# A change to a kernel

A Trainium2 kernel in raw Bass. Each change is traced through the code before it is run; then its result is given, and at the end why.

## The inputs

From the reference program:

~~~python
D_MODEL = 1024
BATCH = 1
SEQ = 256
DEPTH = 2
GRID_W = 64
CTX_LEN = 256
LN_EPS = 1e-5
D_CONV = 512
CONV_WIDTH = 31
N_Q_HEADS = 8
N_KV_HEADS = 2
HEAD_DIM = 64
WINDOW = 128
BLOCK = 128
ROPE_BASE = 10000.0
D_ATTN = N_Q_HEADS * HEAD_DIM
D_KV = N_KV_HEADS * HEAD_DIM
N_MLSTM_HEADS = 4
MLSTM_HEAD_DIM = 128
D_MLSTM = N_MLSTM_HEADS * MLSTM_HEAD_DIM
CHUNK = 64
N_GATE_COLS = 2 * 2 * N_MLSTM_HEADS
N_BRANCHES = 3
IN_SPLITS = (2 * D_CONV, D_ATTN, D_KV, D_KV, D_MLSTM, D_MLSTM, D_MLSTM, D_MLSTM, N_GATE_COLS, N_BRANCHES * D_MODEL)
D_IN = 2 * D_CONV + D_ATTN + 2 * D_KV + 4 * D_MLSTM + N_GATE_COLS + N_BRANCHES * D_MODEL
N_EXPERTS = 16
N_GROUPS = 4
EXPERTS_PER_GROUP = N_EXPERTS // N_GROUPS
TOP_K = 2
D_EXPERT = 512
kernel_name = "hybrid_conv_swa_mlstm_moe_dit"
_drawn_inputs = setup_inputs
def setup_inputs(seed: int = 0) -> dict:
    key = jax.random.key(seed)
    ks = iter(jax.random.split(key, 40))
    f32 = jnp.float32
    def nrm(shape, scale):
        return jax.random.normal(next(ks), shape, f32) * scale
    D = D_MODEL
    beta = (8.0 * DEPTH) ** -0.25
    f_bias = jnp.linspace(3.0, 6.0, N_MLSTM_HEADS, dtype=f32)
    ig_b = nrm((DEPTH, 2, N_MLSTM_HEADS), 0.1)
    fg_b = f_bias + nrm((DEPTH, 2, N_MLSTM_HEADS), 0.1)
    return {
        "x": nrm((BATCH, SEQ, D), 1.0),
        "c": nrm((BATCH, D), 1.0),
        "ctx": nrm((BATCH, CTX_LEN, D), 1.0),
        "c_ctx": nrm((D,), 1.0),
        "ln_in_g": 1.0 + nrm((D,), 0.02),
        "ln_in_b": nrm((D,), 0.02),
        "w_router": nrm((D, N_EXPERTS), D ** -0.5),
        "b_router": nrm((N_EXPERTS,), 0.01),
        "w_mod": nrm((DEPTH, D, 6 * D), D ** -0.5),
        "b_mod": nrm((DEPTH, 6 * D), 0.02),
        "w_in": nrm((DEPTH, D, D_IN), D ** -0.5),
        "conv_w": nrm((DEPTH, CONV_WIDTH, D_CONV), CONV_WIDTH ** -0.5),
        "conv_b": nrm((DEPTH, D_CONV), 0.02),
        "conv_ln_g": 1.0 + nrm((DEPTH, D_CONV), 0.02),
        "conv_ln_b": nrm((DEPTH, D_CONV), 0.02),
        "w_a_out": nrm((DEPTH, D_CONV, D), D_CONV ** -0.5),
        "attn_sink": nrm((DEPTH, N_Q_HEADS), 0.5),
        "w_b_out": nrm((DEPTH, D_ATTN, D), D_ATTN ** -0.5),
        "mlstm_gate_b": jnp.stack([ig_b, fg_b], axis=2),
        "mlstm_norm_g": 1.0 + nrm((DEPTH, D_MLSTM), 0.02),
        "w_c_out": nrm((DEPTH, D_MLSTM, D), D_MLSTM ** -0.5),
        "w_out": nrm((DEPTH, D, D), beta * D ** -0.5),
        "ln1_g": 1.0 + nrm((DEPTH, D), 0.02),
        "ln1_b": nrm((DEPTH, D), 0.02),
        "moe_w_gu": nrm((DEPTH, N_EXPERTS, D, 2 * D_EXPERT), D ** -0.5),
        "moe_w_dn": nrm((DEPTH, N_EXPERTS, D_EXPERT, D), beta * D_EXPERT ** -0.5),
        "ln2_g": 1.0 + nrm((DEPTH, D), 0.02),
        "ln2_b": nrm((DEPTH, D), 0.02),
    }
def setup_inputs(seed=0):
    import zlib
    import numpy as np
    out = dict(_drawn_inputs(seed))
    spreads = {}
    factors = {'conv_b': 6.042,
     'conv_ln_g': 7.382,
     'conv_ln_b': 8.0,
     'attn_sink': 22.82,
     'mlstm_norm_g': 7.351}
    for name, (base, spread) in spreads.items():
        noise = np.random.default_rng([zlib.crc32(name.encode()), seed]).standard_normal(out[name].shape)
        drawn = base * np.exp(spread * noise) if base else spread * noise
        out[name] = __import__('jax').numpy.asarray(drawn.astype(out[name].dtype))
    for name, factor in factors.items():
        out[name] = (out[name] * factor).astype(out[name].dtype)
    return out
~~~

## The kernel

This version passes the check below. Parts that the changes do not touch are left out, as marked.

~~~python
from contextlib import ExitStack
import numpy as np
import concourse.bass as bass
from concourse import mybir
F32 = mybir.dt.float32
ALU = mybir.AluOpType
ACT = mybir.ActivationFunctionType
AX_X = mybir.AxisListType.X
P = 128
D = 1024
KD = D // P
DEPTH = 2
# ... lines 13 to 33 left out
CAP = P // 4
QUAD = P // CAP
NX = KD + FT
NP = NX // 2
# ... lines 38 to 68 left out
SUMMED_HALVES = [x for g in SUMMED_GROUPS for x in MOD_HALVES[g]]
N_QUARTERS = 2 * len(SUMMED_HALVES)
SUMS = [(x, c) for x in SUMMED_UNITS for c in range(2 if x in BOTH_STREAMS else 1)]
SUM_BATCH = 4
# ... lines 73 to 118 left out
        last = (SPREAD_KEPT[layer] * (group + 1) - 1, KD - 1)
# ... lines 120 to 146 left out
def blocks(layer):
    tokens = token_tiles(layer) * P
    return (TOP_K * tokens - NE) // CAP + NE
STAGES = [
    ["constants", "yab0", "yab1", "values", "uT0", "uT1", "arena0", "arena1", "told", "rows"],
# ... lines 152 to 157 left out
    return STAGES[layer][n % len(STAGES[layer])]
def stage_fills(layer, n):
    name, fills = stage_of(layer, n), 0
    for l in range(layer + 1):
# ... lines 162 to 167 stand in the diff
        return []
    if layer == 0:
        return [(p, 0), (p, 1)] if b % QUAD == 2 else []
    return [(p, b % QUAD - 1)] if b % QUAD in (1, 2) else []
def block_quads(layer):
    return (blocks(layer) + QUAD - 1) // QUAD
NORM_TILES = [TT] + [token_tiles(l) for l in range(DEPTH) for which in range(2)]
# ... lines 175 to 184 left out
def on_scalar(which, h, k, tiles):
    if which:
# ... lines 187 to 210 left out
        nt = token_tiles(l)
# ... lines 212 to 262 left out
    for key in order:
# ... lines 264 to 269 left out
def route_constants():
# ... lines 271 to 276 left out
    rows = [np.stack([token + 1, 2 * token + c + 1, 0 * token], 2).reshape(P, 3 * TT) for c in range(2)]
# ... lines 278 to 306 left out
def build(nc, a, out):
    order, place = psum_order()
    with ExitStack() as ctx:
        def sb(name, shape):
            return ctx.enter_context(nc.sbuf_tensor(name, shape, F32))
        H = sb("H", [P, TT, D])
# ... lines 313 to 315 left out
        N_PAD = CT * 2 * (S_LAT + 2 * PAD)
        upad_extra = sb("upad_extra", [P, N_PAD + D])
        upad = upad_extra[:, 0:N_PAD].rearrange("p (a b c) -> p a b c", a=CT, b=2)
        extra = upad_extra[:, N_PAD:N_PAD + D]
# ... lines 320 to 333 left out
        before = consts[:, 1, 2 * S_LAT + 3 * P:2 * S_LAT + 4 * P]
        ident = sb("ident", [P, P])
# ... lines 336 to 356 left out
        st = sb("st", [P, TT, 12])
        mv = sb("mv", [P, TT, 2])
# ... lines 359 to 387 left out
        n_blocks = [blocks(l) for l in range(DEPTH)]
# ... lines 389 to 408 left out
        in_place = routing[:, 0:2 * TT * CAP].rearrange("p (c t r) -> p c t r", c=2, t=TT)
        o = 2 * TT * CAP
# ... lines 411 to 433 left out
        route_row = mqk[:, 7, 0:MAX_BLOCKS + 1 + S_LAT + 6 * TT + 1 + MAX_BLOCKS + QUAD * TT - 1]
        o = MAX_BLOCKS + 1
        block_from, latent_row = route_row[:, 0:o], route_row[:, o:o + S_LAT]
        place_row, place_in_block = latent_row[:, 0:P], latent_row[:, 0:CAP]
        o += S_LAT
        r_told = route_row[:, o:o + 6 * TT].rearrange("p (c t s) -> p c t s", c=2, s=3)
        o += 6 * TT
        quarter_row, block_ids, block_ends = route_row[:, o:o + 1], route_row[:, o + 1:o + 1 + MAX_BLOCKS], route_row[:, o + 1 + MAX_BLOCKS:]
        x_blk = convT[:, :, :].rearrange("p a b -> p (a b)").rearrange("p (u d) -> p u d", u=2)
# ... lines 443 to 449 stand in the diff
        hT_blk = v_tok[:, 0:2, :]
        values = mv_tok[:, :, :, :].rearrange("p a b c -> p (a b c)")
        staging = {f"{name}{x}": buf[:, 4 * x:4 * x + 4, :].rearrange("p a b -> p (a b)")
                   for name, buf in (("yab", yab), ("uT", uT), ("arena", arena)) for x in range(2)}
        staging["values"] = values[:, 0:2 * D]
        staging["context"] = H[:, 2:4, :].rearrange("p a b -> p (a b)")
# ... lines 456 to 460 left out
        staging["rows"] = upad_extra[:, N_PAD - D:N_PAD + D]
        ln_rows = mo_tok[:, :, :, :].rearrange("p a b c -> p (a b c)")
        ln_g, ln_b = ln_rows[:, 0:D], ln_rows[:, D:2 * D]
        def ln_rows_of(w):
            return (ln_g, ln_b) if w % 2 == 0 else g_rows
        g_rows = [qkT[:, 4:6, :].rearrange("p a b -> p (a b)"),
# ... lines 467 to 480 left out
        sum_bufs = [extra[:, 0:512], extra[:, 512:1024], qkT[:, 4, :], qkT[:, 5, :]]
# ... lines 482 to 492 left out
        def sem(name):
            return ctx.enter_context(nc.semaphore(name))
# ... lines 495 to 504 left out
        rows_used = sem("ln_rows_used")
# ... lines 506 to 511 left out
        ln_var, ln_std = sem("ln_var"), sem("ln_std")
# ... lines 513 to 534 left out
        down_drained = sem("block_down_drained")
# ... lines 536 to 539 left out
        w_used = [sem(f"expert_pair_used{x}") for x in range(NP)]
        up_ready, down_ready = w_used[KD // 2 - 1], w_used[NP - 1]
        quad_loaded = [sem(f"quad_tokens_loaded{u}") for u in range(2)]
        us_stored = [sem(f"token_rows_stored{t}") for t in range(TT)]
# ... lines 544 to 549 stand in the diff
        def bank(*key):
            return psum[place[key][0]]
        def wait_ready(eng, *key):
            eng.wait_ge(ready[place[key][0]], place[key][1] + 1)
# ... lines 554 to 556 left out
        def wait_drained(eng, *key):
            eng.wait_ge(drained[place[key][0]], place[key][1] + 1)
# ... lines 559 to 570 left out
        def drained_of(*key):
            return drained[place[key][0]]
        pairs_done = [0, len(attention_pairs(0))]
        blk_base = [sum(n_blocks[:l]) for l in range(DEPTH)]
# ... lines 575 to 577 left out
        def down_bank(l, b):
            return psum[D_BANK[0 if l else b % 2]][:, 0:2 * P]
# ... lines 580 to 583 left out
        def token_bank(t, q):
            return psum[QUAD + q][:, t * 2 * P:(t + 1) * 2 * P]
# ... lines 586 to 691 left out
        def _(sp):
            def load(key):
# ... lines 694 to 696 left out
                if kind == "mod":
                    u, half = key[2:]
# ... lines 699 to 724 left out
                for dst, src in pairs:
                    sp.dma_start(dst, src).then_inc(loaded[s], 16)
# ... lines 727 to 740 left out
            def wait_stage_free(l, name):
# ... lines 742 to 759 left out
                elif name == "gain":
                    wait_ready(sp, "table", l)
                    sp.wait_ge(rows_used, 2 * l + 2)
                elif name == "bias":
                    sp.wait_ge(rows_used, 2 * l + 2)
# ... lines 765 to 794 left out
            for dst, src in first_small:
                sp.dma_start(dst, src).then_inc(c_rows_loaded, 16)
# ... lines 797 to 811 left out
            for t in range(2):
                sp.wait_ge(h_ready, sum(NORM_TILES) - 1 + t)
                sp.dma_start(out[0, t * P:(t + 1) * P, :], H[:, t, :]).then_inc(out_sent, 16)
# ... lines 815 to 820 left out
        def _(pool):
            def load_norm_rows(w):
                pool.wait_ge(rows_used, w)
# ... lines 824 to 826 left out
            def load_quarters_to_sum():
                for at in range(N_QUARTERS):
                    m, u, half = SUMMED_HALVES[at // 2]
                    k = 4 * half + 2 * (at % 2)
# ... lines 831 to 836 left out
            def dispatch_and_collect(l):
                nt, nb, nquad = token_tiles(l), n_blocks[l], n_quads[l]
# ... lines 839 to 857 left out
                base = blk_base[l]
                def block_to_token(b):
                    if b >= 2:
                        pool.wait_ge(block_added, QUAD * (b - 1))
                    nc.gpsimd.tensor_scalar(to_token[:, b % 2, :], latent_row, x_row_f[:, b:b + 1], w_slot[:, b:b + 1],
                                            ALU.is_equal, ALU.mult).then_inc(to_token_ready, 1)
                def hidden(b):
                    u = b % 2
                    pool.wait_ge(silu_ready, base + b + 1)
                    if b >= 2:
# ... lines 868 to 879 stand in the diff
                    if b + 1 < nb:
                        hidden(b + 1)
                    if b % QUAD == 0 and b // QUAD + 2 < nquad:
                        gather_quad(b // QUAD + 2)
                    pool.wait_ge(down_drained, base + b + 1)
                    pool.indirect_dma_start(ys, bass.IndirectOffsetOnAxis(y_row[:, b:b + 1], 0), y_blk[:, b % 2, :], None,
                                            bounds_check=QUAD * TOP_K * T - 1, oob_is_err=False)\
                        .then_inc(y_stored[b % 2], 16)
                pool.wait_ge(up_ready, blk_base[l] + nb)
# ... lines 889 to 891 left out
                if l == 0:
                    pool.wait_ge(down_ready, blk_base[l] + nb)
                    for dst, src in reloaded:
                        pool.dma_start(dst, src).then_inc(constants_reloaded, 16)
            for tile, (name, n) in enumerate((("x", S_LAT // P), ("ctx", S_CTX // P))):
                pool.dma_start(H[:, 2 * tile:2 * tile + 2, :],
                               a[name].rearrange("b (t p) d -> p (b t) d", p=P)).then_inc(x_loaded[tile], 16)
            wait_ready(pool, "gate", 0, 0)
            pool.dma_start(ln_g, a["ln_in_g"].partition_broadcast(P)).then_inc(ln_loaded, 16)
            pool.dma_start(ln_b, a["ln_in_b"].partition_broadcast(P)).then_inc(ln_loaded, 16)
            pool.wait_ge(consts_set, 1)
            for dst, src in setup:
                pool.dma_start(dst, src).then_inc(setup_loaded, 16)
# ... lines 905 to 939 left out
        def _(pe):
            def mm(dst, lhsT, rhs, start=True, stop=True):
                return nc.tensor.matmul(dst, lhsT, rhs, start=start, stop=stop)
# ... lines 943 to 968 left out
            for l in range(DEPTH):
                nt = token_tiles(l)
                n = nt * P
                def modulation(x):
                    m, u, half = x
# ... lines 974 to 984 left out
                def add_partitions(batch):
                    sums = SUMS[SUM_BATCH * batch:SUM_BATCH * (batch + 1)]
                    pe.wait_ge(summed, 4 * SUMMED_UNITS.index(sums[-1][0]) + 4)
# ... lines 988 to 1022 left out
                def transposes(which, h, ks=range(KD // 2)):
                    pe.wait_ge(h_ready, norm_tiles(2 * l + which) + 2 * h + 2)
# ... lines 1025 to 1196 left out
                    last = nc.tensor.transpose(bank("cols", l)[:, i * 64:(i + 1) * 64], src, ident[0:64, 0:64])
# ... lines 1198 to 1245 left out
                for j in range(KD):
                    cols = (j % 2) * P
# ... lines 1248 to 1395 left out
                nb, nquad = n_blocks[l], n_quads[l]
                base, qbase = blk_base[l], quad_base[l]
                def quad_transposes(p, i):
# ... lines 1399 to 1401 left out
                    if l:
                        pe.wait_ge(quads_drained[1 - i], qbase + p + i)
                        pe.wait_ge(hidT_drained, base + QUAD * (p - 1) + 1 + i)
# ... lines 1405 to 1410 left out
                def up(b, pieces, loads):
                    for k in pieces:
# ... lines 1413 to 1415 left out
                        for q in range(QUAD):
                            last = mm(up_bank(l, b)[q * CAP:(q + 1) * CAP, :],
                                      xT_blk[:, (b // QUAD) % 2, k, (b % QUAD) * CAP:(b % QUAD + 1) * CAP],
# ... lines 1419 to 1421 left out
                def hidden_transposes(b):
                    pe.wait_ge(up_drained, base + b + 1)
                    if l:
                        pe.wait_ge(hidT_drained, base + b)
                        for i in range(2):
                            pe.wait_ge(quads_drained[i], qbase + min((b + QUAD - 1 - i) // QUAD, nquad - 1) + 1)
                    elif b >= 2:
                        pe.wait_ge(hidT_drained, b - 1)
                    for q in range(QUAD):
                        rows = slice(q * CAP, (q + 1) * CAP)
                        last = mm(hidden_bank(l, b)[rows, :], hid_blk[:, b % 2, rows], ident[:, :])
                    last.then_inc(hidT_ready, 1)
                def down(b, loads):
                    pe.wait_ge(hidT_drained, base + b + 1)
                    if l:
                        pe.wait_ge(down_drained, base + b)
                    elif b >= 2:
                        pe.wait_ge(down_drained, b - 1)
                    for x in range(FT):
                        if x % 2 == 0:
                            pe.wait_ge(w_loaded[(KD + x) // 2], loads)
                        for q in range(QUAD):
                            last = mm(down_bank(l, b)[q * CAP:(q + 1) * CAP, :],
                                      hT_blk[:, b % 2, x * CAP:(x + 1) * CAP],
                                      part(KD + x)[:, q * 2 * P:(q + 1) * 2 * P], x == 0, x == FT - 1)
# ... lines 1447 to 1453 stand in the diff
                            rows = slice(q * CAP, (q + 1) * CAP)
                            last = mm(token_bank(t, q), to_token[rows, b % 2, t * P:(t + 1) * P], y_blk[rows, b % 2, :],
# ... lines 1456 to 1461 stand in the diff
                    loads_before = loads
                    if b < nb:
                        e = pe.value_load(expert_id[0:1, b:b + 1], min_val=0, max_val=NE - 1)
                        loads = e * 16 + 16 * (NE * l + 1)
                        if b % QUAD == 0:
                            for i in range(2):
                                pe.wait_ge(quads_drained[i], qbase + b // QUAD + 1)
                        if base + b >= 2:
                            pe.wait_ge(up_drained, base + b - 1)
# ... lines 1471 to 1473 left out
                                pe.wait_ge(drained[bk], use)
                    if b:
                        hidden_transposes(b - 1)
                    if b < nb:
# ... lines 1478 to 1491 stand in the diff
        @block.scalar
        def _(act):
            chain = [0]
            def link(ins):
                chain[0] += 1
                ins.then_inc(act_chain, 1)
                act.wait_ge(act_chain, chain[0])
            f = nc.scalar.activation
            for dst, src in small:
                act.dma_start(dst, src).then_inc(rows_loaded, 16)
            wait_drained(act, "c")
            f(cT[:, :, MOD_AT:MOD_AT + 2], cT[:, :, MOD_AT:MOD_AT + 2], ACT.Silu).then_inc(c_ready, 1)
            def norm_std(w, h):
                act.wait_ge(ln_var, norm_steps(w) + h + 1)
                f(sd[:, 2 * h:2 * h + 2], mv[:, 2 * h:2 * h + 2, 1], ACT.Sqrt, bias=eps[:, :]).then_inc(ln_std, 1)
            def norm_std_of_tile(t):
                act.wait_ge(ln_var, norm_steps(2 * DEPTH - 1) + t + 1)
                f(sd[:, t:t + 1], mv[:, t:t + 1, 1], ACT.Sqrt, bias=eps[:, :]).then_inc(ln_std, 1)
            act.wait_ge(consts_set, 1)
            norm_std(0, 0)
            for l in range(DEPTH):
                nt = token_tiles(l)
                n = nt * P
                def keep_rows(g):
# ... lines 1516 to 1518 left out
                    f(mod_rows, psum[MOD_BANK][:, :], ACT.Copy).then_inc(mod_kept, 1)
                if l == 0:
                    norm_std(0, 1)
                    for h in range(2):
                        for k in FIRST_K[:2]:
                            wait_ready(act, "tr1", 0, h, k)
                            f(uT[:, 2 * k:2 * k + 2, h * 256:(h + 1) * 256],
                              bank("tr1", 0, h, k)[:, :].rearrange("p (c t) -> p c t", c=2), ACT.Copy)\
                                .then_inc(drained_of("tr1", 0, h, k), 1)
                    keep_rows(0)
                def w_of(which):
                    return 2 * l + which
# ... lines 1531 to 1537 left out
                def modulate(which, h, k):
# ... lines 1539 to 1546 left out
                    last.then_inc(drained_of(*key), 1)
                def norm_and_modulate(which):
# ... lines 1549 to 1556 left out
                    for h in range(tiles // 2):
# ... lines 1558 to 1561 left out
                        if which:
# ... lines 1563 to 1569 left out
                            f(router_rows[:, h * 256:(h + 1) * 256], bank("router", l, h)[:, 0:256], ACT.Copy)\
                                .then_inc(drained_of("router", l, h), 1)
                def natural(t):
                    for c in range(2):
                        wait_ready(act, "nat", l, t, c)
                        f(u_nat[:, t, :].rearrange("p (k r) -> p r k", k=KD)[:, c * 64:(c + 1) * 64, :],
                          bank("nat", l, t, c)[:, :].rearrange("p (r k) -> p r k", k=KD), ACT.Copy)\
                            .then_inc(drained_of("nat", l, t, c), 1)
# ... lines 1578 to 1582 left out
                for j in range(CT):
# ... lines 1584 to 1586 left out
                    f(arena[:, 4 + j % 2, 0:n], bank("gate", l, j)[:, 0:n], ACT.Sigmoid).then_inc(drained_of("gate", l, j), 1)
                wait_ready(act, "v", l)
                f(v_tok[:, :, :], bank("v", l)[:, :].rearrange("p (t d) -> p t d", t=TT), ACT.Copy)\
                    .then_inc(drained_of("v", l), 1)
                wait_ready(act, "ig", l)
                f(gate_sums, bank("ig", l)[:, :], ACT.Copy).then_inc(drained_of("ig", l), 1)
                for t in (4, 0, 1, 2, 3):
                    w = T if t >= 4 else n
                    wait_ready(act, "qk", l, t)
                    f(qkT[:, t, 0:w], bank("qk", l, t)[:, 0:w], ACT.Copy).then_inc(drained_of("qk", l, t), 1)
# ... lines 1597 to 1602 left out
                for t in range(8):
                    w = n if t < 4 else T
                    wait_ready(act, "mqk", l, t)
                    f(mqk[:, t, 0:w], bank("mqk", l, t)[:, 0:w], ACT.Copy,
                      scale=1.0 if t < 4 else K_SCALE).then_inc(drained_of("mqk", l, t), 1)
                def conv_copy(parts):
                    wait_ready(act, parts, l)
                    f(conv_kept[parts][:, 0:n], bank(parts, l)[:, 0:n], ACT.Copy).then_inc(drained_of(parts, l), 1)
                def values(c):
                    for h in range(TT // 2):
                        wait_ready(act, "mv", l, c, h)
                        key = ("mv", l, c, h)
                        f(mv_tok[:, 2 * h:2 * h + 2, 2 * c:2 * c + 2, 0:MH],
                          bank(*key)[:, :].rearrange("p (t g d) -> p t g d", t=2, g=2), ACT.Copy)\
                            .then_inc(drained_of(*key), 1)
                        if (c, h) == (1, 0):
                            conv_copy("mean_parts")
                def output_gates(c):
                    for h in range(nt // 2):
                        key = ("mo", l, c, h)
                        wait_ready(act, *key)
                        f(mo_tok[:, 2 * h:2 * h + 2, 2 * c:2 * c + 2, :],
                          bank(*key)[:, :].rearrange("p (t g d) -> p t g d", t=2, g=2), ACT.Copy if c else ACT.Sigmoid)\
                            .then_inc(drained_of(*key), 1)
# ... lines 1627 to 1635 left out
                act.wait_ge(rows_used, 2 * l + 1)
# ... lines 1637 to 1639 left out
                f(yab[:, 0, 0:n], bank("var", l)[:, 0:n], ACT.Sqrt, bias=eps[:, :]).then_inc(drained_of("var", l), 1)
# ... lines 1641 to 1645 left out
                def probs(i):
# ... lines 1647 to 1649 left out
                    for u in range(2):
                        f(probs_buf[i % 2][u][:, k0:k1], bank("S", l, i, u)[:, k0:k1], ACT.Exp, scale=A_SCALE,
                          bias=a_neg[:, i % 4, u:u + 1], accum_out=a_sum[:, (i // 2) % 2, 2 * p + u:2 * p + u + 1])\
                            .then_inc(drained_of("S", l, i, u), 1)
                    f(a_ez[:, (i // 2) % 2, 2 * p:2 * p + 2], a_z[:, i % 4, :], ACT.Exp).then_inc(p_exp, 1)
                def keep_spread(group):
                    act.wait_ge(spread_ready, spread_before(l) + group + 1)
                    rows = spread_rows[l][group]
                    src = psum[MOD_BANK][:, :]
                    f(rows, src if l == 0 else src.rearrange("p (x t) -> p x t", x=2), ACT.Copy).then_inc(spread_kept, 1)
# ... lines 1660 to 1663 left out
                for i in range(len(pairs) + 4):
                    if 0 <= i - 2 < len(pairs):
# ... lines 1666 to 1670 left out
                        for u in range(2):
                            wait_ready(act, "PT", l, m, u)
                            f(pT_buf[(m // 2) % 2][:, k0 // P:k1 // P, (2 * u + p) * P:(2 * u + p + 1) * P],
                              bank("PT", l, m, u)[:, k0:k1].rearrange("p (k q) -> p k q", q=P), ACT.Copy)\
                                .then_inc(drained_of("PT", l, m, u), 1)
                    if 2 <= i < len(pairs):
                        probs(i)
                    if i % 2 == 0 and 0 <= i - 4 < len(pairs):
                        x = i // 2 - 2
                        wait_ready(act, "PV", l, x)
                        f(rden_buf, bank("PV", l, x)[:, 2 * P:4 * P], ACT.Copy).then_inc(rden_kept, 1)
# ... lines 1682 to 1704 left out
                for group, rows in enumerate(spread_rows[l]):
                    if l == 0:
                        f(gate_of(0, 0, group), rows, ACT.Sigmoid).then_inc(spread_gates_ready, 1)
                    else:
                        f(sig[:, 2 * group:2 * group + 2, 0:S_LAT], rows, ACT.Sigmoid).then_inc(spread_gates_ready, 1)
# ... lines 1710 to 1715 left out
                for j in range(spread, KD):
                    if j == spread + 1:
                        for h in range(NH):
                            wait_ready(act, "yc", l, h)
                            f(yc[:, h, 0:n], bank("yc", l, h)[:, 0:n], ACT.Copy).then_inc(drained_of("yc", l, h), 1)
# ... lines 1721 to 1724 left out
                    for b, key in enumerate(BRANCHES):
                        wait_ready(act, key, l, j)
                        f(gate_of(l, j, b), bank(key, l, j)[:, 0:n], ACT.Sigmoid)\
                            .then_inc(drained_of(key, l, j), 1)
                def gate_rows(which):
# ... lines 1730 to 1736 stand in the diff
                if l == 0:
                    keep_rows(3)
                norm_and_modulate(1)
                wait_ready(act, "scores", l)
                f(r_sc[:, 0:nt, :], bank("scores", l)[:, 0:nt * NE].rearrange("p (t e) -> p t e", t=nt),
                  ACT.Sigmoid).then_inc(drained_of("scores", l), 1)
# ... lines 1743 to 1748 left out
                nb, nquad = n_blocks[l], n_quads[l]
                base, qbase = blk_base[l], quad_base[l]
                def quad_copy(p, i):
                    act.wait_ge(quads_ready[i], qbase + p + 1)
                    if p >= 2:
                        act.wait_ge(up_ready, base + QUAD * (p - 1))
                    f(xT_blk[:, p % 2, 4 * i:4 * i + 4, :], quad_bank(l, p, i)[:, :].rearrange("p (k t) -> p k t", k=4), ACT.Copy)\
                        .then_inc(quads_drained[i], 1)
                def hidden_copy(b):
                    act.wait_ge(hidT_ready, base + b + 1)
                    if b >= 2:
                        act.wait_ge(down_ready, base + b - 1)
                    f(hT_blk[:, b % 2, :], hidden_bank(l, b), ACT.Copy).then_inc(hidT_drained, 1)
                def silu(b):
                    act.wait_ge(up_ready, base + b + 1)
                    if b >= 2:
                        act.wait_ge(up_drained, base + b - 1)
                    f(silu_blk[:, b % 2, :], up_bank(l, b)[:, 0:P], ACT.Silu)
                    f(gated_blk[:, b % 2, :], up_bank(l, b)[:, P:2 * P], ACT.Copy).then_inc(silu_ready, 1)
                def output(b):
                    act.wait_ge(down_ready, base + b + 1)
# ... lines 1770 to 1777 stand in the diff
                    f(y_blk[:, u, :], down_bank(l, b), ACT.Copy, scale=w_slot[:, b:b + 1]).then_inc(down_drained, 1)
                f(table_row[:, :], eps[:, :], ACT.Silu)
                quad_copy(0, 0)
                for b in range(nb + 1):
# ... lines 1782 to 1785 left out
                    if b >= 2:
                        output(b - 2)
                    if b:
# ... lines 1789 to 1796 stand in the diff
                        act.dma_start(y_tok[t], ys[TOP_K * QUAD * P * t:TOP_K * QUAD * P * (t + 1), :].rearrange("(p r) d -> p (r d)", p=P))\
                            .then_inc(gathered[t], 16)
                    for t in range(nt):
                        gather_tile(t)
                    act.wait_ge(rows_used, 2 * l + 2)
                    gate_rows(1)
            for t in range(2):
                act.wait_ge(ln_var, norm_steps(2 * DEPTH) + t + 1)
                f(sd[:, t:t + 1], mv[:, t:t + 1, 1], ACT.Sqrt, bias=eps[:, :]).then_inc(ln_std, 1)
        @block.vector
        def _(dve):
            v = nc.vector
            chain = [0]
            def link(ins):
                chain[0] += 1
                ins.then_inc(dve_chain, 1)
                dve.wait_ge(dve_chain, chain[0])
# ... lines 1814 to 1825 left out
            v.tensor_copy(cT[:, :, MOD_AT:MOD_AT + 2], bank("c")[:, 0:16].rearrange("p (c k) -> p k c", c=2))\
                .then_inc(drained_of("c"), 1)
            def statistics(t):
                v.bn_stats(st[:, t, 0:6], H[:, t, 0:512])
                link(v.bn_stats(st[:, t, 6:12], H[:, t, 512:1024]))
                return v.bn_aggr(mv[:, t, :], st[:, t, :])
            def norm_half(w, h):
                pair = (2 * h, 2 * h + 1)
                for t in pair:
                    last = statistics(t)
                last.then_inc(ln_var, 1)
# ... lines 1837 to 1841 left out
            def norm_tile(t):
                v.bn_aggr(mv[:, t, :], st[:, t, :]).then_inc(ln_var, 1)
# ... lines 1844 to 1847 left out
            def gain_and_bias(w, t):
                l, which = divmod(w, 2)
                g_row, b_row = ln_rows_of(w)
                dve.wait_ge(ln_loaded, 32 * (w + 1))
                wait_ready(dve, "tr2" if which else "tr1", l, t // 2, KD // 2 - 1 if w else FIRST_K[-1])
# ... lines 1853 to 1857 left out
                else:
                    ins.then_inc(rows_used, 1)
                    dve.wait_ge(rows_used, w + 1)
            def fold_norm(w, tiles=slice(0, KD)):
                l, which = divmod(w, 2)
# ... lines 1863 to 1875 left out
            v.tensor_copy(smallT[:, :, :], prep[:, 0:120].rearrange("p (l c) -> p l c", l=DEPTH))\
                .then_inc(drained_of("prep"), 1)
# ... lines 1878 to 1881 left out
            for l in range(DEPTH):
# ... lines 1883 to 1885 left out
                def modulation(g):
                    wait_ready(dve, "modt", g)
                    group = MOD_GROUPS[g]
                    cols = bank("modt", g)[:, 0:8 * len(group)].rearrange("p (j s c) -> p j s c", j=4, c=2)
# ... lines 1890 to 1896 left out
                    last.then_inc(drained_of("modt", g), 1)
# ... lines 1898 to 1911 left out
                def modulate(which):
                    dve.wait_ge(folded, 2 * l + which + 2 if l or which else 1)
                    tiles = nt if which else TT
                    for h in range(tiles // 2):
                        for k in range(KD // 2):
# ... lines 1917 to 1925 left out
                            last.then_inc(drained_of(*key), 1)
# ... lines 1927 to 1931 left out
                for j in range(CT):
                    wait_ready(dve, "val", l, j)
                    wait_drained(dve, "gate", l, j)
                    v.tensor_tensor(upad[:, j, 0:streams, PAD:PAD + S_LAT],
                                    bank("val", l, j)[:, 0:n].rearrange("p (s t) -> p s t", s=streams),
                                    arena[:, 4 + j % 2, 0:n].rearrange("p (s t) -> p s t", s=streams), ALU.mult)\
                        .then_inc(drained_of("val", l, j), 1)
# ... lines 1939 to 1941 left out
                if l == 0:
                    wait_ready(dve, "taps")
                    v.tensor_copy(cwT[:, :, :, :], bank("taps")[:, 0:8 * TAPS]
                                  .rearrange("p (l j w) -> p l j w", l=DEPTH, j=CT)).then_inc(drained_of("taps"), 1)
                    wait_drained(dve, "taps")
                wait_ready(dve, "igs", l)
                v.tensor_scalar(grow[:, 7, :], bank("igs", l)[:, :], gate_bias[:, l:l + 1], None, ALU.add)\
                    .then_inc(drained_of("igs", l), 1)
# ... lines 1950 to 2055 left out
                v.tensor_copy(gate_cols[:, :, :], bank("cols", l)[:, :].rearrange("p (i r) -> p i r", i=8))\
# ... lines 2057 to 2078 left out
                def outputs(i):
                    h, d = UNITS[i]
                    r = 32 * d + h
                    for half in range(nt // 2):
# ... lines 2083 to 2089 left out
                        dst = hacc[:, 2 * half:2 * half + 2, h, :]
# ... lines 2091 to 2132 left out
                def sum_half(x):
                    m, u, half = x
# ... lines 2135 to 2155 left out
                for j in range(KD):
                    for b, (key, gkey) in enumerate((("ya", "bga"), ("yb", "bgb"), ("yc_", "bgc"))):
# ... lines 2158 to 2162 left out
                        dst = merged[:, j, 0:n] if b == 0 else sig[:, 6, 0:n]
# ... lines 2164 to 2180 left out
                for key in out_keys(l):
# ... lines 2182 to 2191 left out
                    v.tensor_tensor(tmp, src, g, ALU.mult).then_inc(drained_of(*key), 1)
# ... lines 2193 to 2249 left out
                v.tensor_scalar(r_cnt[:, 0:(nt + 1) * NE], bank("count", l)[:, 0:(nt + 1) * NE], float(D_CONV), None,
                                ALU.mult).then_inc(drained_of("count", l), 1)
                wait_drained(dve, "count", l)
                total = r_cnt[:, nt * NE:(nt + 1) * NE]
                nb, steps = n_blocks[l], nt * P // CAP - 1
# ... lines 2255 to 2295 left out
                for c in range(2):
                    v.scalar_tensor_tensor(in_place[:, c, 0:nt, :],
                                           r_place[:, c, 0:nt].unsqueeze(2).broadcast_to([P, nt, CAP]), float(CAP),
                                           place_in_block.unsqueeze(1).broadcast_to([P, nt, CAP]), ALU.add, ALU.is_equal)
# ... lines 2300 to 2307 left out
                v.tensor_copy(table, bank("table", l)[:, 0:3 * MAX_BLOCKS]).then_inc(drained_of("table", l), 1)
# ... lines 2309 to 2311 left out
                for i in range(QUAD):
                    last = v.tensor_copy(x_row[i * CAP:(i + 1) * CAP, :], x_row_f[i * CAP:(i + 1) * CAP, i:MAX_BLOCKS:QUAD])
                last.then_inc(routed, 1)
                if l == 0:
                    link(v.tensor_scalar(no_row, no_row, quarter_row, None, ALU.add))
                    link(v.scalar_tensor_tensor(y_row_f, table[:, MAX_BLOCKS:2 * MAX_BLOCKS], float(QUAD), no_row, ALU.mult, ALU.add))
# ... lines 2318 to 2327 left out
                for e in range(1, NE):
                    before_e = dve.value_load(blocks_to[0:1, e - 1:e], min_val=1, max_val=n_blocks[l])
                    for x in range(NP):
                        pair = (e - 1) * NP + x
                        dve.wait_ge(w_staged[stage_of(l, pair)], 16 * stage_fills(l, pair))
                        dve.wait_ge(w_used[x], before_e + blk_base[l])
                        n = index[("expert", l, x)]
# ... lines 2335 to 2352 stand in the diff
                        wait_drained(dve, "g2", l, 2 * (t // 2) + c)
                    link(v.tensor_tensor(y, y, g_rows[t // 2], ALU.mult))
                    link(v.tensor_tensor(H[:, t, :], H[:, t, :], y, ALU.add))
                if l < DEPTH - 1:
                    for h in range(nt // 2):
# ... lines 2358 to 2370 stand in the diff
INPUTS = ["x", "c", "ctx", "c_ctx", "ln_in_g", "ln_in_b", "w_router", "b_router", "w_mod", "b_mod", "w_in", "conv_w",
          "conv_b", "conv_ln_g", "conv_ln_b", "w_a_out", "attn_sink", "w_b_out", "mlstm_gate_b", "mlstm_norm_g",
          "w_c_out", "w_out", "ln1_g", "ln1_b", "moe_w_gu", "moe_w_dn", "ln2_g", "ln2_b"]
def kernel(**inputs):
# ... lines 2375 to 2387 left out
~~~

## The check

Each version is built for the chip and then run in the instruction-level simulator with its race detector on. The run must end, and the outputs must be finite and agree with the reference within bounds. A version can fail by a data race, a semaphore race, a deadlock, NaN or inf, wrong values, a read of memory that it has not written, or a refusal by the build. The simulator fills memory that was never written with NaN and refuses most reads of bytes that still belong to an earlier tile. The race detector takes semaphore waits and drains, with what follows from them, as order. Queue order serves between TensorE's matmuls and transposes, except in the row-tile case below; on another engine it does not order a compute instruction's write after an earlier compute instruction's read, whatever the distance. It also counts as data races, when nothing orders them, two engines on one PSUM bank and 32-partition quadrant, reads included; two matmuls from different row tiles of one tiling mode into one bank and quadrant; and two Pool instructions in which different Q7 cores both read or both write the same 16 partitions, the cores being counted from each operand's start partition. A wait on an engine's compute instruction covers its earlier compute instructions. Most reads of SBUF or PSUM bytes last written under another tensor's name are refused, padding included.

## Change 1, to the kernel above

~~~diff
--- before.py
+++ after.py
@@ -162,6 +162,7 @@
         parts = N_STAGED if l < layer else n + 1
         fills += sum(stage_of(l, x) == name for x in range(parts))
     return fills
+RESIDUAL_AT = blocks(DEPTH - 1) - 6
 def quad_halves(layer, b):
     p = b // QUAD + 1
     if p >= block_quads(layer):
@@ -443,7 +444,8 @@
         xT_blk = mo_tok[:, :, :, :].rearrange("p a b c -> p (a b c)").rearrange("p (u k t) -> p u k t", u=2, k=KD)
         y_blk = qkT[:, 0, :].rearrange("p (u c) -> p u c", u=2)
         to_token = qkT[:, 1, :].rearrange("p (u t) -> p u t", u=2)
-        g2_last = extra
+        g2_blk = extra[:, 0:2 * P]
+        y_raw = extra[:, 2 * P:6 * P].rearrange("p (u c) -> p u c", u=2)
         silu_blk = qkT[:, 2, 0:2 * P].rearrange("p (u c) -> p u c", u=2)
         gated_blk = qkT[:, 2, 2 * P:4 * P].rearrange("p (u c) -> p u c", u=2)
         hid_blk = qkT[:, 3, 0:2 * P].rearrange("p (u c) -> p u c", u=2)
@@ -544,6 +546,7 @@
         route_row_loaded, routed = sem("routing_constants_loaded"), sem("slot_rows_ready")
         y_stored = [sem(f"block_output_stored{u}") for u in range(2)]
         routing_steps = sem("routing_steps_done")
+        y_ready = sem("block_output_scaled")
         to_token_ready, block_added = sem("block_to_token_ready"), sem("block_added_to_tokens")
         gathered = [sem(f"outputs_gathered{t}") for t in range(TT)]
         dve_chain, act_chain, out_sent = sem("dve_chain"), sem("act_chain"), sem("out_sent")
@@ -868,12 +871,22 @@
                         pool.wait_ge(hidT_ready, base + b - 1)
                     nc.gpsimd.tensor_tensor(hid_blk[:, u, :], gated_blk[:, u, :], silu_blk[:, u, :], ALU.mult)\
                         .then_inc(up_drained, 1)
+                def block_output(b):
+                    pool.wait_ge(down_drained, base + b + 1)
+                    if b >= 2:
+                        pool.wait_ge(block_added, QUAD * (b - 1))
+                    nc.gpsimd.tensor_tensor(y_blk[:, b % 2, :], y_raw[:, b % 2, :], g2_blk, ALU.mult).then_inc(y_ready, 1)
                 if l == 0:
                     hidden(0)
+                else:
+                    for half in range(2):
+                        wait_drained(pool, "g2", l, half)
                 for b in range(nb):
                     if l:
                         block_to_token(b)
                         hidden(b)
+                        if b:
+                            block_output(b - 1)
                         if b % QUAD == 0 and b // QUAD + 2 < nquad:
                             gather_quad(b // QUAD + 2)
                         continue
@@ -1447,7 +1460,7 @@
                         if x % 2:
                             last.then_inc(w_used[(KD + x) // 2], 1)
                 def add_to_tokens(b):
-                    pe.wait_ge(down_drained, base + b + 1)
+                    pe.wait_ge(y_ready, b + 1)
                     pe.wait_ge(to_token_ready, b + 1)
                     for t in range(nt):
                         for q in range(QUAD):
@@ -1456,6 +1469,11 @@
                                       (b, t) == (0, 0), (b, t) == (nb - 1, nt - 1))
                             if t == nt - 1:
                                 last.then_inc(block_added, 1)
+                def add_residual():
+                    pe.wait_ge(rows_used, 2 * l + 2)
+                    for t in range(nt):
+                        for q in range(QUAD):
+                            mm(token_bank(t, q), ident[:, :], H[:, t, q * 2 * P:(q + 1) * 2 * P], False, False)
                 wait_routing(pe, l, COUNTED)
                 loads = None
                 for b in range(nb + 1):
@@ -1478,14 +1496,18 @@
                         up(b, (4, 5), loads)
                         for p, i in quad_halves(l, b):
                             quad_transposes(p, i)
-                    if l and b >= 2:
+                    if l and 2 <= b < nb:
                         add_to_tokens(b - 2)
+                    if l and b == RESIDUAL_AT:
+                        add_residual()
                     if b < nb:
                         up(b, (6, 7), loads)
                     if b:
                         down(b - 1, loads_before)
-                pe.wait_ge(down_drained, base + nb)
+                    if l and b == nb:
+                        add_to_tokens(b - 2)
                 if l == 0:
+                    pe.wait_ge(down_drained, base + nb)
                     gate_rows(1, G2)
                 else:
                     add_to_tokens(nb - 1)
@@ -1730,7 +1752,13 @@
                     for c in range(nt // 2 * 2):
                         key = ("g1" if which == 0 else "g2", l, c)
                         wait_ready(act, *key)
-                        dst = g2_last if which and l else g_rows[c // 2]
+                        if which and l:
+                            for x in range(2):
+                                rows = slice((2 * c + x) * CAP, (2 * c + x + 1) * CAP)
+                                last = f(g2_blk[rows, :], bank(*key)[rows, x * 2 * P:(x + 1) * 2 * P], ACT.Copy)
+                            last.then_inc(drained_of(*key), 1)
+                            continue
+                        dst = g_rows[c // 2]
                         f(dst[:, (c % 2) * 512:(c % 2 + 1) * 512], bank(*key)[:, :], ACT.Copy)\
                             .then_inc(drained_of(*key), 1)
                 gate_rows(0)
@@ -1770,8 +1798,8 @@
                     u = b % 2
                     if l:
                         if b >= 2:
-                            act.wait_ge(block_added, QUAD * (b - 1))
-                        f(y_blk[:, u, :], down_bank(l, b), ACT.Copy).then_inc(down_drained, 1)
+                            act.wait_ge(y_ready, b - 1)
+                        f(y_raw[:, u, :], down_bank(l, b), ACT.Copy).then_inc(down_drained, 1)
                         return
                     if b >= 2:
                         act.wait_ge(y_stored[u], 16 * (b // 2))
@@ -1789,8 +1817,8 @@
                         hidden_copy(b - 1)
                     for p, i in quad_halves(l, b) if b < nb else []:
                         quad_copy(p, i)
-                output(nb - 1)
                 if l == 0:
+                    output(nb - 1)
                     for u in range(2):
                         act.wait_ge(y_stored[u], 16 * stores_before(l + 1, u))
                     def gather_tile(t):
@@ -2335,18 +2363,14 @@
                         v.tensor_copy(ring[:, n % NS, :], staging[stage_of(l, pair)]).then_inc(w_loaded[x], 16)
                     if l == 0 and 0 <= e - FIRST_GAIN < nt:
                         gain_and_bias(2 * l + 1, e - FIRST_GAIN)
+                if l:
+                    last = nb - 1
+                    dve.wait_ge(down_ready, blk_base[l] + nb)
+                    dve.wait_ge(block_added, QUAD * (last - 1))
+                    dve.wait_ge(y_ready, last)
+                    v.tensor_tensor(y_blk[:, last % 2, :], down_bank(l, last), g2_blk, ALU.mult).then_inc(y_ready, 1)
                 def add_experts(t):
                     y = y_tok[t][:, 0:D]
-                    if l:
-                        dve.wait_ge(block_added, QUAD * n_blocks[l])
-                        for half in range(2):
-                            wait_drained(dve, "g2", l, half)
-                        for q in range(QUAD):
-                            cols = slice(q * 2 * P, (q + 1) * 2 * P)
-                            last = v.tensor_tensor(y[:, cols], token_bank(t, q), g2_last[:, cols], ALU.mult)
-                        link(last)
-                        link(v.tensor_tensor(H[:, t, :], H[:, t, :], y, ALU.add))
-                        return
                     dve.wait_ge(gathered[t], 16 * (l + 1))
                     link(v.tensor_tensor(y, y, y_tok[t][:, D:2 * D], ALU.add))
                     for c in range(2):
@@ -2358,13 +2382,21 @@
                         for t in (2 * h, 2 * h + 1):
                             add_experts(t)
                         norm_half(2 * l + 2, h)
+            dve.wait_ge(block_added, QUAD * n_blocks[DEPTH - 1])
             for t in range(2):
-                add_experts(t)
-                statistics(t).then_inc(ln_var, 1)
+                sums = st[:, 2 * t:2 * t + 2, :].rearrange("p a b -> p (a b)")
+                for q in range(QUAD):
+                    last = v.bn_stats(sums[:, 6 * q:6 * q + 6], token_bank(t, q))
+                link(last)
+                v.bn_aggr(mv[:, t, :], sums).then_inc(ln_var, 1)
             dve.wait_ge(ln_loaded, 32 * (2 * DEPTH + 1))
             for t in range(2):
                 dve.wait_ge(ln_var, norm_steps(2 * DEPTH) + t + 1)
-                link(v.scalar_tensor_tensor(H[:, t, :], H[:, t, :], mv[:, t, 0:1], ln_g, ALU.subtract, ALU.mult))
+                for q in range(QUAD):
+                    cols = slice(q * 2 * P, (q + 1) * 2 * P)
+                    last = v.scalar_tensor_tensor(H[:, t, cols], token_bank(t, q), mv[:, t, 0:1], ln_g[:, cols],
+                                                  ALU.subtract, ALU.mult)
+                link(last)
                 dve.wait_ge(ln_std, norm_steps(2 * DEPTH) + t + 1)
                 link(v.reciprocal(rstd[:, t:t + 1], sd[:, t:t + 1]))
                 v.scalar_tensor_tensor(H[:, t, :], H[:, t, :], rstd[:, t:t + 1], ln_b, ALU.mult, ALU.add).then_inc(h_ready, 1)
~~~

### Trace

1. Hunks in order.
 - `RESIDUAL_AT = blocks(DEPTH - 1) - 6`: a new constant.
 - `g2_last = extra` becomes `g2_blk` (extra columns 0:256) and `y_raw` (256:768, two slots).
 - New semaphore `y_ready`.
 - Pool: `block_output(b)` multiplies `y_raw` by `g2_blk` into `y_blk`; layer 1 first waits for g2 to be drained.
 - PE: `add_to_tokens` waits on `y_ready`; `add_residual` adds H through `ident`; the add for block nb-2 moves behind `down(nb-1)`; the tail `down_drained` wait is kept for layer 0 only.
 - ACT: gate rows go to `g2_blk` by quadrant; `output` fills `y_raw`; layer 1 has no `output(nb-1)`.
 - DVE: multiplies the last block itself; the final norm reads `token_bank` directly.

2. Constants. Layer 1 has 2 token tiles (`for t in range(2)`, 256 tokens), so `blocks(1)` = (512-16)//32+16 = 31 and RESIDUAL_AT = 25. `blocks` is defined above that line. Blocks run 0..30, and the PE loop runs b = 0..31.

3. Is the g2 layout right? A down result has quadrant q at partitions 32q, holding weight columns `q * 2 * P:(q + 1) * 2 * P`. The gate copy takes rows `(2 * c + x) * CAP` from bank c, columns 256x. That is model column 512c+256x = 256(2c+x), the columns of quadrant 2c+x. The old code copied all 128 partitions of the bank as one broadcast row, so every quadrant has the values. The starts are 0, 32, 64 and 96. The second copy of each bank carries the drained increment and covers the first, and the count per bank is unchanged.

4. Does anything else own `extra` in this phase? `g2_last` held all 1024 columns from the gate copy to the end of the kernel, so no other user fitted there. `g2_blk` lies inside 0:256. `y_raw` is written by ACT, which previously wrote the same bytes and had to have made the waits for them. All of it is tensor `upad_extra`. Where ACT calls `gate_rows(1)` in layer 1 is left out; DVE's old wait on the same keys shows it is called. Pool's multiply follows `wait_drained(pool, "g2", l, half)`.

5. Slot reuse of `y_raw`. ACT `output(b)` for b >= 2 waits `y_ready` >= b-1, which means `block_output(b-2)` is done. For b=2 the value is 1; for b=17, 16; for b=29, 28. Pool reads after `down_drained` >= base+b+1, the increment of the writing copy. The slots are closed both ways. The operands of the multiply are all SBUF and start at partition 0, so each Q7 core keeps its own 16 partitions, and no PSUM is touched.

6. Slot reuse of `y_blk`. Pool `block_output(b)` waits `block_added` >= 4(b-1), which is add b-2 complete: four increments per block, one per q at t=1. DVE for block 30 waits 4·29 = 116, add 28, the last reader of slot 0. Pool's own write of slot 0 for block 28 is covered by `y_ready` >= 30. The first write in layer 1 comes after down(0) and its drain, hence after the PE readers of `qkT`.

7. Is `y_ready` raced by two incrementing engines? Pool makes increments 1..30 (blocks 0..29, from `if b: block_output(b - 1)` with b up to 30). DVE waits for 30 before making 31. The order is total. PE waits 1..31 and ACT waits 1..28.

8. Can the queues lock? Take PE b=10. `hidden_transposes(9)` needs Pool `hidden(9)`. Ahead of that on Pool are `block_output(7)`, in Pool trip 8 (with `gather_quad(4)` behind it), and `block_to_token(9)`. The former needs ACT `output(7)`, in ACT trip 9, fed by down(7) from PE trip 8. The latter needs `block_added` >= 32, add 7, from PE trip 9. Both are met. Next, `add_to_tokens(8)` needs `y_ready` 9, `block_output(8)` in Pool trip 9, which needs ACT `output(8)` in trip 10. In ACT trip 10 four lines precede it and are left out. The old PE add waited for that same `output(8)` at that same place, before `up(10)` finished, so those lines cannot need `up(10)`. There is no cycle.

9. The tail. PE b=30 adds block 28. PE b=31 does transposes 30, then down(30), which needs `hidT_drained` and `down_drained` >= base+30. `output(29)` is in ACT trip 31, before `hidden_copy(30)`, and needs down(29) and `y_ready` 28. PE then adds block 29 with `y_ready` 30. DVE meets its `down_ready`, 116 and 30, writes slot 0 and makes 31, and PE adds block 30. No printed wait asks for `down_drained` base+31 in layer 1: the PE one sits under `l == 0`, and Pool's is in the layer 0 part after `continue`. Does DVE collide in the down bank? ACT's last read there preceded down(30), and PE writes only banks 4..7 afterwards.

10. `add_residual` at b=25. It writes banks 4..7 with start False. `add_to_tokens(0)` started each bank at t=0, which clears the bits, and wrote the t=1 columns. By the Trainium skill's PSUM page the bits are then set on those columns over all quadrants, so the identity product accumulates. The output is 256 columns per bank. H as moving operand with `ident` gives H itself, and columns `q * 2 * P` agree with bank QUAD+q.

11. Row tiles. The adds use row tile q of 32 rows into bank 4+q, while the residual spans all 128 rows. The forbidden pair is two row tiles of one tiling mode; here the modes differ, and the full-height matmul overlaps row group q. The Trainium skill's TensorE page says matmuls complete in program order. That closes it.

12. Is H final at b=25? PE waits `rows_used` >= 4, incremented by the last `gain_and_bias(3, t)`. The layer 1 call is left out. SP's "gain" stage and Pool's next norm-row load wait on the same value. Nothing after the printed expert loop makes that call, so it is not behind that loop.

13. Final norm. DVE waits `block_added` >= 124 = 4·31, which covers the residual too. The `st` slices for t=0 and t=1 are rows 0:2 and 2:4, 24 values each, four 6-value groups of 256 elements: equal counts, giving mean and variance over 1024. `link(last)` comes before `bn_aggr`. `ln_var` gets one increment per tile, as before. The subtraction takes one PSUM tensor, an SBUF row and a pointer scalar, within the one-PSUM-input rule. Writing H is ordered after the PE read by the 124 wait. Before the second pass over H, `link(last)` covers the four pieces.

14. Values. Previously H + g2·Σ(w·y); now Σ w·(g2·y) + H. This is equal up to fp32 rounding.

15. Forecast. The riskiest new access is the full-height residual matmul into banks under accumulation together with its read of H. The start at block 0, the `rows_used` wait and PE program order close it. The unseen placement of `gain_and_bias(3)` and `gate_rows(1)` leaves a small risk of deadlock. The printed lines point to a pass.

Verdict before the run: it passes the check (chance of passing: 84 in 100).

### Result

The version passed the check. It also gave the right result on a Trainium2 chip.

## Why change 1 passed

A near version failed with a semaphore race:

~~~text
SemaphoreRace: DVE (I-16670) increments semaphore 221:block_output_scaled from 30 to 31 and is not ordered after PE (I-11492)'s wait for it >= 30, which can be met by Pool (I-1636) (incremented it to 30) and also by this update: on hardware the wait may pass after either.
~~~

From that version to this one:

~~~diff
--- before.py
+++ after.py
@@ -2368,4 +2368,5 @@
                     dve.wait_ge(down_ready, blk_base[l] + nb)
                     dve.wait_ge(block_added, QUAD * (last - 1))
+                    dve.wait_ge(y_ready, last)
                     v.tensor_tensor(y_blk[:, last % 2, :], down_bank(l, last), g2_blk, ALU.mult).then_inc(y_ready, 1)
                 def add_experts(t):
~~~

The easiest place to break is `y_ready`, which has two incrementing engines. Pool raises it to 1..30 for blocks 0..29, and DVE raises it to 31 for block 30. PE's `pe.wait_ge(y_ready, b + 1)` asks for 30 before it adds block 29.

DVE's other two waits leave Pool's last increment open. `block_added` >= 4·29 = 116 proves add 28, hence only 29 Pool increments. `down_ready` proves down(30), whose own `down_drained` wait proves ACT's copy for block 29, not Pool's multiply of it. Without `dve.wait_ge(y_ready, last)`, DVE could make the thirtieth increment. PE could then read `y_blk` slot 1 before block 29's scaled result was there.

That is the near version's message: PE's wait for >= 30 can be met by Pool and also by DVE's update. The one differing line waits for 30, which only Pool can supply, so DVE's increment always comes last. The rule that one wait must not be open to different increments comes from the check and the message; the counts come from the code.

The trace in hindsight. The forecast was right. Step 7 decided it: Pool makes 1..30, DVE waits for 30 before 31, and PE waits for 1..31, all confirmed on recount. It did not spell out that 116 and `down_ready` guarantee only 29 Pool increments.



Step 8 inferred what four left-out ACT lines can need. Step 12 rested on the unprinted layer 1 call of `gain_and_bias`, and step 4 on the unprinted call of `gate_rows(1)`. The pass settles for the simulator the doubts about deadlock, the read of H and the full-height residual beside the row-tiled adds. The chip run gave the right result too, though it does not prove every order.

To carry over. When a second engine takes over the last increment of a counting semaphore, check that its increment is ordered after the first engine's final one, as by a wait for that count, or after the wait that the final one meets. Waits on neighbouring semaphores may prove only the count one short of it.
